# A change to a kernel

A Trainium2 kernel in raw Bass. Each change is traced through the code before it is run; then its result is given, and at the end why.

## The inputs

From the reference program:

~~~python
D_MODEL = 1024
BATCH = 1
SEQ = 128
DEPTH = 2
DEC_BATCH = 1
DEC_SEQ = 256
PAST_LEN = 128
GRID_W = 64
N_MIXERS = 2
N_DIFF = (DEPTH + 1) // 2
N_MLA = DEPTH // 2
N_MOD = 9
D_FF = 2816
DIFF_HEADS = 8
DIFF_HD = 64
DIFF_VD = 2 * DIFF_HD
MLA_HEADS = 16
MLA_NOPE = 64
MLA_ROPE = 32
MLA_QK = MLA_NOPE + MLA_ROPE
MLA_VD = 64
Q_RANK = 768
KV_RANK = 256
ROPE_THETA = 10000.0
EPS = 1e-6
Q_BLOCK = 128
DIFF_SCALE = DIFF_HD ** -0.5
MLA_SCALE = MLA_QK ** -0.5
kernel_name = "diffmla_macaron_adaln_prefix_step"
~~~

The reference program's inputs, by name, type and shape:

~~~text
x_prompt: float32 [1, 128, 1024]
x_sample: float32 [1, 256, 1024]
c: float32 [1, 1024]
cache_diff_k: float32 [1, 1, 128, 8, 2, 64]
cache_diff_v: float32 [1, 1, 128, 8, 128]
cache_mla_ckv: float32 [1, 1, 128, 256]
cache_mla_kpe: float32 [1, 1, 128, 32]
c_ctx: float32 [1024]
w_mod: float32 [2, 1024, 9216]
b_mod: float32 [2, 9216]
norm_g: float32 [2, 3, 1024]
ffn_w_in: float32 [2, 2, 1024, 5632]
ffn_w_out: float32 [2, 2, 2816, 1024]
diff_w_qkv: float32 [1, 1024, 3072]
diff_q_norm: float32 [1, 64]
diff_k_norm: float32 [1, 64]
diff_lambda: float32 [1, 4, 64]
diff_subln: float32 [1, 128]
diff_w_o: float32 [1, 1024, 1024]
mla_w_down: float32 [1, 1024, 1056]
mla_q_a_norm: float32 [1, 768]
mla_kv_a_norm: float32 [1, 256]
mla_w_q_up: float32 [1, 768, 1536]
mla_w_kv_up: float32 [1, 256, 2048]
mla_q_norm: float32 [1, 96]
mla_k_norm: float32 [1, 96]
mla_w_o: float32 [1, 1024, 1024]
~~~

## The kernel

This version passes the check below. Parts that the changes do not touch are left out, as marked.

~~~python
import math
from contextlib import ExitStack
import concourse.bass as bass
from concourse import mybir
import numpy as np
F32 = mybir.dt.float32
F32R = mybir.dt.float32r
ALU = mybir.AluOpType
ACT = mybir.ActivationFunctionType
AX = mybir.AxisListType
D = 1024
FF = 2816
P = 128
KD = D // P
KF = FF // P
T = 384
# ... lines 17 to 20 left out
NB = T // P
EPS = 1e-6
DEPTH = 2
DIFF_HEADS, DIFF_HD, DIFF_VD = 8, 64, 128
MLA_HEADS, NOPE, ROPE, MLA_VD = 16, 64, 32, 64
QK = NOPE + ROPE
Q_RANK, KV_RANK = 768, 256
DIFF_SCALE = DIFF_HD ** -0.5
# ... lines 29 to 37 stand in the diff
_n = 0
for _name, _i, _count, _width in _ORDER:
    PHASE[_name, _i] = (_n, _count, _width)
    _n += _count
PANELS = _n
SLOTS = 3
# ... lines 44 to 60 left out
PANEL = [(name, i, width) for name, i, count, width in _ORDER for _ in range(count)]
# ... lines 62 to 68 left out
def build_step(nc, d, o):
    ctx = ExitStack()
    with ctx:
        def sem(name):
            return ctx.enter_context(nc.semaphore(name))
        def sb(name, shape, dt=F32, where=ctx):
            return where.enter_context(nc.sbuf_tensor(name, shape, dt))
# ... lines 76 to 82 left out
        h_hi, h_lo = hx_hi[:, :, 0:T], hx_lo[:, :, 0:T]
# ... lines 84 to 103 left out
        ident = sb("ident", [P, P])
# ... lines 105 to 116 left out
        gm = sb("gm", [P, 2, QK])
        gmT = sb("gmT", [QK, 2])
        kgain = sb("kgain", [QK, 1])
        subg = sb("subg", [P, 2])
        gdown = sb("gdown", [P, KD])
        lamp = sb("lamp", [P, 4, DIFF_HD])
        lamt = sb("lamt", [P, 2, DIFF_HD])
# ... lines 124 to 132 stand in the diff
        wm = sb("wm", [P, WM_SLOTS, D], where=ffn)
        mod_prod = sb("mod_prod", [P, D], where=ffn)
# ... lines 135 to 168 left out
        with ExitStack() as part:
            mv_all = sb("mv_all", [P, 4, D], where=part)
            mqT = sb("mqT", [QK, MLA_HEADS, T], where=part)
            kpe = sb("kpe", [P, 4, ROPE], where=part)
            kpg = sb("kpg", [P, 4, ROPE], where=part)
            kps = sb("kps", [P, 4, ROPE], where=part)
            kpss = sb("kpss", [P, 4], where=part)
# ... lines 176 to 183 left out
            mkT = sb("mkT", [P, MLA_HEADS, 4 * P], where=part)
            with ExitStack() as part2:
# ... lines 186 to 192 stand in the diff
                maT = sb("maT", [P, 4, ROW], where=part2)
        mkT_flat = mkT[:].rearrange("p h t -> p (h t)")
        cn = mkT_flat[:, 0:NB * D].rearrange("p (b c) -> p b c", b=NB)
        cks = mkT_flat[:, NB * D:NB * (D + KV_RANK)].rearrange("p (b c) -> p b c", b=NB)
# ... lines 197 to 207 left out
        ps = ctx.enter_context(nc.psum_tensor("ps", [P, 8, ROW], F32))
# ... lines 209 to 211 left out
        params_in = sem("params_in")
# ... lines 213 to 219 left out
        panel_used = sem("panel_used")
# ... lines 221 to 293 left out
        oT_ready = sem("oT_ready")
        oT_hi = sem("oT_hi")
# ... lines 296 to 310 stand in the diff
        x_last = sem("x_last")
        mkheads = sem("mkheads")
        cn_done = sem("cn_done")
# ... lines 314 to 316 left out
        kpe_ready = sem("kpe_ready")
# ... lines 318 to 351 left out
        HALF = 1024
        RAW = 2
        HALF_NO = {n: i for i, n in enumerate((0, 1, 2, PHASE["out", 0][0] + 2 * KD + 1, PHASE["wo", 0][0] + 1,
                                               PHASE["wo", 0][0] + 3, PHASE["in", 1][0] + 3, PHASE["in", 2][0] + 3,
# ... lines 356 to 362 stand in the diff
                on_act = k % 2 == 0 if n in DEFER else n in PLAIN and k == 1
                CTX_COUNT[n, k] = (on_act, 1 + sum(1 for a, _ in CTX_COUNT.values() if a == on_act))
# ... lines 365 to 375 left out
        def temp(n, k):
            return hn[:, k % 3, :] if n in DEFER else hf[:, k % 4, :]
# ... lines 378 to 384 stand in the diff
                     19: 0, 9: 6, 10: 7, 11: 6, 20: 7, 21: 6, 22: 7, 23: 6, 24: 7, 25: 7, 26: 7, 27: 7}
        TURN_FREE = {20: 10, 21: 11, 22: 20, 23: 21, 24: 22, 25: 24, 26: 25, 27: 26}
        TURN_COUNT = {t: i + 1 for i, t in enumerate(TURN_BANK)}
        DVE_TURNS = (8, 13, 17, 19)
        ACT_TURNS = tuple(t for t in TURN_BANK if t not in DVE_TURNS)
        CORE_TURNS = {1: (20, 21), 2: (22, 23), 3: (24,), 4: (25,), 5: (26,), 6: (27,)}
        def qpanel(c, kh):
# ... lines 392 to 409 left out
        V_PARTS = ((0, 0), (1, 0), (0, 1), (2, 0), (1, 1), (2, 1))
# ... lines 411 to 444 left out
        def _(sp):
            def load(n, name, i, at):
                slot, width = n % SLOTS, PHASE[name, i][2]
                if n >= SLOTS:
                    sp.wait_ge(panel_used, n - SLOTS + 1)
                sp.dma_start(w_raw[:, slot, 0:width], src_of(name, i)[at]).then_inc(w_loaded[slot], 16)
# ... lines 451 to 493 left out
        def _(pool):
            nc.gpsimd.memset(condT, 0.0).then_inc(condT_zero, 1)
            nc.gpsimd.memset(ident[:], 0.0).then_inc(pool_consts, 1)
# ... lines 497 to 514 left out
        def _(act):
            def high(n):
                name, i, width = PANEL[n]
                slot = n % SLOTS
                act.wait_ge(w_loaded[slot], 16 * (n // SLOTS + 1))
                if n >= SLOTS:
                    act.wait_ge(panel_used, n - SLOTS + 1)
                nc.scalar.activation(w_hi[:, slot, 0:width], w_raw[:, slot, 0:width], ACT.Copy).then_inc(w_hi_done, 1)
            def high_of(name, i, k):
                high(PHASE[name, i][0] + k)
            def high_half(n, half):
                slot = n % SLOTS
                act.wait_ge(w_loaded[slot], 16 * (n // SLOTS + 1))
                if n >= SLOTS:
                    act.wait_ge(panel_used, n - SLOTS + 1)
                cols = half_cols(n, half)
                nc.scalar.activation(w_hi[:, slot, cols], w_raw[:, slot, cols], ACT.Copy).then_inc(
# ... lines 532 to 551 left out
            def norm(n, layer, part):
# ... lines 553 to 555 left out
                for b in range(NB):
                    blk = slice(b * P, (b + 1) * P)
# ... lines 558 to 648 left out
            def ffn_in(f, start=0):
                base = PHASE["in", f][0]
                for m in range(start, KF):
                    if m > 0:
                        high(base + m + 2)
                    act.wait_ge(panel_used, base + m + 1)
                    nc.scalar.activation(sg[:, m % 2, :], ps[:, bank_pair(m), 0:T], ACT.Silu).then_inc(silu_done, 1)
                    act.wait_ge(prod_ready, KF * f + m + 1)
                    nc.scalar.activation(g_hi[:, m, :], prod[:, m % 2, :], ACT.Copy).then_inc(g_hi_done, 1)
# ... lines 658 to 687 left out
            def diff():
                U = 2 * DIFF_HEADS
                base = PHASE["qkv", 0][0]
                def exps(u):
                    act.wait_ge(nm_ready, u + 1)
                    for j, (qb, at, slots) in enumerate(pieces(u)):
                        cols = slice(at, at + len(slots) * P)
# ... lines 695 to 699 left out
                def head_squares(c):
                    b0 = 3 * (c % 2)
                    act.wait_ge(panel_used, base + 2 * c + 2)
# ... lines 703 to 709 left out
                def evac_turn(i):
                    act.wait_ge(tr_ready, i + 1)
                    nc.scalar.activation(ddst(TURN_SEQ[i]), ps[:, 6 + i % 2, :].rearrange("p (h t) -> p h t", h=4),
                                         ACT.Copy).then_inc(tr_done, 1)
                def values_of(half, blk, bank):
                    nc.scalar.activation(v_all[:, 1 + blk, half * ROW:(half + 1) * ROW], ps[:, bank, :],
                                         ACT.Copy).then_inc(v_done, 1)
                def evac_aT(u):
# ... lines 718 to 721 left out
                    nc.scalar.activation(aT[:, u % 2, 0:n], ps[:, 6, 0:n], ACT.Copy).then_inc(at_done, 1)
# ... lines 723 to 756 left out
                act.wait_ge(panel_used, base + 10)
# ... lines 758 to 765 left out
                for u in range(U + 3):
# ... lines 767 to 774 left out
                    elif u == 8:
                        act.wait_ge(v_block, 2)
                        values_of(1, 1, V_BANK[1])
                        act.wait_ge(panel_used, base + 12)
# ... lines 779 to 785 left out
                    if u == U - 1:
                        high_of("wo", 0, 2)
# ... lines 788 to 790 left out
                        exps(u + 2)
                out_head(DIFF_HEADS - 1)
# ... lines 793 to 799 stand in the diff
                    nc.scalar.activation(h_hi[:, j, :], ps[:, C_BANK[j], 0:T], ACT.Copy,
                                         scale=gdown[:, j:j + 1]).then_inc(cT_hi, 1)
                def q_squares(c):
                    b0 = 3 * (c % 2)
                    act.wait_ge(panel_used, qpanel(c, 1) + 1)
# ... lines 805 to 815 left out
                def key_squares(half):
                    if half:
                        act.wait_ge(last_keys, 1)
                    else:
                        act.wait_ge(panel_used, kvpanel(0, 0) + 1)
# ... lines 821 to 825 left out
                def key_roots(half):
                    act.wait_ge(mred_done, 5 + half)
                    nc.scalar.activation(rms[:, 0:32], ssq[:, 0:32], ACT.Sqrt, bias=epsc[:, 0:1],
                                         scale=1.0 / QK).then_inc(mrms_done, 1)
                def values(half, slot):
                    if slot < 3:
                        act.wait_ge(kv_values, 3 * half + slot + 1)
                    else:
                        act.wait_ge(panel_used, kvpanel(1, half) + 1)
                    nc.scalar.activation(mv_all[:, slot, half * ROW:(half + 1) * ROW], ps[:, V_BANKS[half][slot], :],
                                         ACT.Copy).then_inc(mv_done, 1)
                def evac(t):
                    act.wait_ge(mtr_ready, TURN_COUNT[t])
                    src = ps[0:QK, TURN_BANK[t], :].rearrange("p (h t) -> p h t", h=4)
                    if t < 12:
                        nc.scalar.activation(mdst(t), src, ACT.Copy).then_inc(mtr_act, 1)
                    else:
                        act.wait_ge(kgain_ready, 1)
                        nc.scalar.activation(mdst(t), src, ACT.Copy, scale=kgain[:, 0:1]).then_inc(mtr_act, 1)
# ... lines 845 to 860 stand in the diff
                act.wait_ge(latent_sq, 1)
                nc.scalar.activation(kvstd[:], dss[:, :, 2], ACT.Sqrt, bias=epsc[:, 0:1],
                                     scale=1.0 / KV_RANK).then_inc(kvstd_ready, 1)
# ... lines 864 to 913 left out
                def exps(u):
# ... lines 915 to 917 left out
                    for j, (qb, at, slots) in enumerate(mla_pieces(u)):
                        cols = slice(at, at + len(slots) * P)
# ... lines 920 to 922 left out
                def evac_aT(u):
# ... lines 924 to 927 left out
                    nc.scalar.activation(maT[:, u % 4, 0:n], ps[:, 4 + u % 2, 0:n], ACT.Copy).then_inc(mat_done, 1)
# ... lines 929 to 939 left out
                high_of("wo", 1, 1)
                high_of("wo", 1, 2)
            for dst, name in ((bmod, "b_mod"), (norm_g, "norm_g")):
                act.dma_start(dst[:], d[name]).then_inc(small_in, 16)
            first_norm()
# ... lines 945 to 951 stand in the diff
            norm(1, 0, 1)
            act.wait_ge(panel_used, PHASE["qkv", 0][0])
# ... lines 954 to 965 left out
            act.wait_ge(panel_used, PHASE["down", 0][0])
            act.wait_ge(mod_step, 2 * (MODS - FIRST_MODS))
            act.dma_start(cck[:], d["cache_ckv"]).then_inc(mla_in, 16)
            act.dma_start(kpe[:, 0, :], d["cache_kpe"]).then_inc(mla_in, 16)
# ... lines 970 to 975 left out
        def _(v):
# ... lines 977 to 979 left out
            def low(n):
                width = PANEL[n][2]
                slot = n % SLOTS
                v.wait_ge(w_hi_done, n + 1)
                nc.vector.tensor_tensor(w_lo[:, slot, 0:width], w_raw[:, slot, 0:width],
                                        w_hi[:, slot, 0:width].bitcast(F32), ALU.subtract).then_inc(w_lo_done, 1)
            def low_of(name, i, k):
                low(PHASE[name, i][0] + k)
            def low_half(n, half):
                slot = n % SLOTS
                cols = half_cols(n, half)
# ... lines 991 to 994 left out
                nc.vector.tensor_tensor(w_lo[:, slot, cols], w_raw[:, slot, cols],
                                        w_hi[:, slot, cols].bitcast(F32), ALU.subtract).then_inc(
# ... lines 997 to 1032 left out
            def invert(n):
                v.wait_ge(ss_ready, n + 1)
                nc.vector.tensor_scalar(var[:], ps[:, 6, T:T + NB], 1.0 / D, EPS, ALU.mult, ALU.add).then_inc(var_ready, 1)
# ... lines 1036 to 1047 left out
            def context(n, k, shift):
                v.wait_ge(h_tmp, lat_val(n, k))
                nc.vector.tensor_scalar(temp(n, k)[:, CTX], temp(n, k)[:, CTX], gmul[:, k, 0:1],
                                        modc[:, shift + k, 0:1], ALU.mult, ALU.add).then_inc(h_ctx, 1)
            def h_low(n, k):
                v.wait_ge(h_hi_done, lat_val(n, k))
                nc.vector.tensor_tensor(h_lo[:, k, :], temp(n, k), h_hi[:, k, :].bitcast(F32),
                                        ALU.subtract).then_inc(h_lo_done, 1)
            def first_norm():
                v.wait_ge(pool_consts, 3)
                nc.vector.tensor_reduce(pick, ident[:].rearrange("p (g c) -> p c g", g=4)[:, 0:2, :], AX.X,
                                        ALU.add).then_inc(pick_ready, 1)
                for k in range(1, KD):
# ... lines 1061 to 1063 left out
                    nc.vector.tensor_tensor(sqacc[:], squares_all[:, 0, :] if k == 1 else sqacc[:],
                                            squares_all[:, k, :], ALU.add).then_inc(sq_added, 1)
# ... lines 1066 to 1142 left out
            def shift_columns(n, layer, part):
                shift = 72 * layer + 24 * part
                hi, lo = xg_of(n)
# ... lines 1146 to 1149 left out
            def xg_low(n, k):
                hi, lo = xg_of(n)
                v.wait_ge(xg_hi_done, xg_val(n, k))
                for s, seg in SEGS:
                    ins = nc.vector.scalar_tensor_tensor(lo[:, k, seg], x[:, k, seg], gmul[:, k, s:s + 1],
# ... lines 1155 to 1163 left out
            def late_norm(f, n, layer, part):
# ... lines 1165 to 1181 left out
                for m in range(2):
                    v.wait_ge(silu_done, KF * f + m + 1)
                    for s, seg in SEGS:
                        ins = nc.vector.scalar_tensor_tensor(prod[:, m, seg], prod[:, m, seg],
# ... lines 1186 to 1197 left out
            def update(k, bank, final=False):
                for s, seg in reversed(SEGS):
                    ins = nc.vector.scalar_tensor_tensor(x[:, k, seg], ps[:, bank, seg], gres[:, k, s:s + 1],
# ... lines 1201 to 1248 left out
            def wo(l, after, late):
# ... lines 1250 to 1253 left out
                if l == 0:
# ... lines 1255 to 1258 left out
                    v.wait_ge(panel_used, base + 2)
# ... lines 1260 to 1267 left out
                for j in range(0 if l else 2, 4):
                    for b in range(2):
# ... lines 1270 to 1276 left out
                        else:
                            v.wait_ge(panel_used, base + j + 1)
# ... lines 1279 to 1285 left out
            def step(ins):
                count[0] += 1
                ins.then_inc(dve, 1)
                v.wait_ge(dve, count[0])
            def rope(X, groups, half, off, blk):
                r = 4 * half
                cos = ropes[:, 0, blk, off:off + r].unsqueeze(1).to_broadcast([P, groups, r])
                sin = ropes[:, 1, blk, off:off + r].rearrange("p (c h f) -> p c h f", c=2, h=2)
                a1 = t1[:, 0:groups, 0:r]
                b1 = t2[:, 0:groups, 0:r]
                X4 = X.rearrange("p g (c h f) -> p g c h f", c=2, h=2)
                B4 = b1.rearrange("p g (c h f) -> p g c h f", c=2, h=2)
                nc.vector.tensor_tensor(a1, X, cos, ALU.mult)
                for h in range(2):
                    sh = sin[:, :, h, :].unsqueeze(1).to_broadcast([P, groups, 2, half])
                    ins = nc.vector.tensor_tensor(B4[:, :, :, h, :], X4[:, :, :, 1 - h, :], sh, ALU.mult)
                step(ins)
                step(nc.vector.tensor_tensor(X, a1, b1, ALU.add))
            def diff():
                step(nc.vector.tensor_scalar(gq[:, 0, :], gq[:, 0, :], DIFF_SCALE, None, ALU.mult))
                step(nc.vector.tensor_scalar(subg[:], subg[:], 1.0 - LAM_INIT, None, ALU.mult))
                for c in range(4):
# ... lines 1308 to 1311 left out
                    nc.vector.tensor_reduce(ssq[:, 0:24].rearrange("p (b g) -> p b g", b=NB),
                                            sq3[:].rearrange("p b (g e) -> p b g e", g=8), AX.X,
                                            ALU.add).then_inc(red_done, 1)
# ... lines 1315 to 1327 left out
                    for b in range(NB):
                        t8 = to[:, b, :].rearrange("p (g e) -> p g e", g=8)
                        g8 = gq[:, is_k, :].unsqueeze(1).to_broadcast([P, 8, DIFF_HD])
                        ins = nc.vector.tensor_tensor(t8, t8, g8, ALU.mult)
# ... lines 1332 to 1347 left out
                def mix(u):
# ... lines 1349 to 1355 left out
                    for j, (qb, at, slots) in enumerate(pieces(u)):
                        cols = slice(at, at + len(slots) * P)
                        ins = nc.vector.scalar_tensor_tensor(a[:, u % 2, cols], e[:, u % 3, 1, cols],
# ... lines 1359 to 1369 left out
                def out_variance(h):
# ... lines 1371 to 1373 left out
                    nc.vector.scalar_tensor_tensor(ovar[:, h % 2, :], oss[:, h % 2, :], 1.0 / DIFF_VD, esq[:, h % 2, :], ALU.mult,
                                                   ALU.add).then_inc(ovar_ready, 1)
                def out_low(h):
                    v.wait_ge(oT_hi, h + 1)
                    hi, lo = wo_from(0, h)
                    nc.vector.scalar_tensor_tensor(lo, ps[:, 6, 0:T], subg[:, 0:1], hi.bitcast(F32), ALU.mult,
                                                   ALU.subtract).then_inc(oT_lo, 1)
# ... lines 1381 to 1384 left out
                for u in range(U + 3):
# ... lines 1386 to 1399 left out
                    if u == 4:
                        low_of("wo", 0, 0)
                    elif u == 15:
                        low_of("wo", 0, 2)
# ... lines 1404 to 1411 stand in the diff
                                                         accum_out=dss[:, b, n:n + 1])
                if n < 2:
                    step(ins)
                else:
                    ins.then_inc(latent_sq, 1)
            def rope_heads(t4):
                cos = ropes[:, 0, :, 64:64 + ROPE].unsqueeze(2).to_broadcast([P, 2, 4, ROPE])
                X = t4[:, 0:2, :, NOPE:QK]
# ... lines 1420 to 1422 left out
                for b in range(2):
# ... lines 1424 to 1426 left out
                    for h in range(2):
                        sh = sin[:, :, h, :].unsqueeze(1).to_broadcast([P, 4, 2, 8])
                        ins = nc.vector.tensor_tensor(B4[:, :, :, h, :], X4[:, :, :, 1 - h, :], sh, ALU.mult)
                step(ins)
                return nc.vector.tensor_tensor(X, a1, b1, ALU.add)
            def mla():
# ... lines 1433 to 1439 left out
                nc.vector.tensor_tensor(cck_lo[:], cck[:], cck_hi[:].bitcast(F32), ALU.subtract).then_inc(cck_step, 1)
                def rest(j):
                    v.wait_ge(cT_hi, j + 1)
                    nc.vector.scalar_tensor_tensor(h_lo[:, j, :], ps[:, C_BANK[j], 0:T], gdown[:, j:j + 1],
                                                   h_hi[:, j, :].bitcast(F32), ALU.mult,
                                                   ALU.subtract).then_inc(cT_lo, 1)
                def q_sums(c):
                    v.wait_ge(msq_done, c + 1)
                    nc.vector.tensor_reduce(ssq[:, 0:12].rearrange("p (b g) -> p b g", b=NB),
                                            msq3[:, :, 0:T].rearrange("p b (g e) -> p b g e", g=4), AX.X,
                                            ALU.add).then_inc(mred_done, 1)
# ... lines 1451 to 1467 left out
                def key_sums(half):
# ... lines 1469 to 1472 left out
                    nc.vector.tensor_tensor(s4, s4, kpss[:].unsqueeze(2).to_broadcast([P, 4, 8]),
                                            ALU.add).then_inc(mred_done, 1)
# ... lines 1475 to 1483 left out
                def key_rope(half):
                    for b in range(4):
                        ins = nc.vector.tensor_tensor(mkn(half, b)[:, :, NOPE:QK],
                                                      kpg[:, b, :].unsqueeze(1).to_broadcast([P, 8, ROPE]),
                                                      r4[:, b, :].unsqueeze(2).to_broadcast([P, 8, ROPE]), ALU.mult)
                    ins.then_inc(mkheads, 1)
                def evac(t):
                    v.wait_ge(mtr_ready, TURN_COUNT[t])
                    src = ps[0:QK, TURN_BANK[t], :].rearrange("p (h t) -> p h t", h=4)
                    if t < 12:
                        nc.vector.tensor_copy(mdst(t), src).then_inc(mtr_dve, 1)
# ... lines 1495 to 1517 stand in the diff
                nc.vector.tensor_scalar(qeps[:], dtot[:], EPS / Q_RANK, EPS * EPS, ALU.mult,
                                        ALU.add).then_inc(qeps_ready, 1)
# ... lines 1520 to 1523 left out
                step(nc.vector.reciprocal(kvr[:], kvstd[:]))
                nc.vector.tensor_tensor(cks, cn[:, :, Q_RANK:D], kvr[:].unsqueeze(2).to_broadcast([P, NB, KV_RANK]),
# ... lines 1526 to 1531 stand in the diff
                q_scaled(0)
                low(qpanel(2, 0))
# ... lines 1534 to 1569 left out
                def scale(u):
# ... lines 1571 to 1575 left out
                    for j, (qb, at, slots) in enumerate(mla_pieces(u)):
                        cols = slice(at, at + len(slots) * P)
# ... lines 1578 to 1584 left out
                for u in range(U + 6):
# ... lines 1586 to 1597 left out
                    if u >= 9 and u % 4 == 1:
# ... lines 1599 to 1601 left out
                        nc.vector.tensor_copy(h_hi[:, pr, :], ps[:, bank, 0:T]).then_inc(mo_hi, 1)
                        v.wait_ge(mo_hi, pr + 1)
                        nc.vector.tensor_tensor(h_lo[:, pr, :], ps[:, bank, 0:T],
                                                h_hi[:, pr, :].bitcast(F32), ALU.subtract).then_inc(mo_lo, 1)
                v.wait_ge(out_done, 48)
                low_of("wo", 1, 1)
                low_of("wo", 1, 2)
# ... lines 1609 to 1621 stand in the diff
            wo(0, (0, 2), 2)
            late_norm(1, 2, 0, 2)
# ... lines 1624 to 1635 left out
        def _(pe):
            def mm3(out, l_hi, l_lo, r_hi, r_lo, first, last):
                nc.tensor.matmul(out, l_hi, r_hi, start=first, stop=False)
                nc.tensor.matmul(out, l_hi, r_lo, start=False, stop=False)
                return nc.tensor.matmul(out, l_lo, r_hi, start=False, stop=last)
# ... lines 1641 to 1682 left out
            def ffn_in(f, n):
# ... lines 1684 to 1689 left out
                def early(m, k):
                    hi, lo = xg_of(n)
# ... lines 1692 to 1695 left out
                if n in DEFER:
# ... lines 1697 to 1704 left out
                    mm.then_inc(panel_used, 1)
# ... lines 1706 to 1710 left out
                    mm.then_inc(panel_used, 1)
                else:
# ... lines 1713 to 1743 left out
                    def tile(m, k, half):
# ... lines 1745 to 1753 left out
                        if half and k == KD - 1:
                            mm.then_inc(panel_used, 1)
# ... lines 1756 to 1811 left out
                for m in range(2, KF):
# ... lines 1813 to 1821 left out
                    mm.then_inc(panel_used, 1)
            def ffn_out(f):
                base = PHASE["out", f][0]
                rb = RES_BASE["out", f]
                kh = KF // 2
                for dc in range(KD):
                    if dc >= 2:
                        pe.wait_ge(x_done, rb + dc - 1)
                    for half in range(2):
                        n = base + 2 * dc + half
                        pe.wait_ge(w_lo_done, n + 1)
                        for k in range(kh):
                            if dc == 0 and (k == 0 or half and k == kh - 1):
                                pe.wait_ge(g_ready, KF * f + (kh if not half else KF - 1 if k == 0 else KF))
                            mm = mm3(ps[:, 6 + dc % 2, 0:T], *w_tile(n % SLOTS, k), g_hi[:, kh * half + k, :],
                                     g_lo[:, kh * half + k, :], half == 0 and k == 0, half == 1 and k == kh - 1)
                        mm.then_inc(panel_used, 1)
# ... lines 1839 to 1844 left out
            def wo(layer, parts=None, done=0):
                base = PHASE["wo", layer][0]
                rb = RES_BASE["wo", layer]
                for j in range(done, 4):
# ... lines 1849 to 1855 left out
                    if j % 2 == 0:
# ... lines 1857 to 1860 left out
                        mm.then_inc(panel_used, 1)
                    else:
                        for b in range(2):
# ... lines 1864 to 1868 left out
                            mm.then_inc(out_ready if b == 0 else panel_used, 1)
                if layer == 0:
                    pe.wait_ge(x_done, rb + 6)
            def project(n, kh, per, width, hk, banks, first, last, waits=None, fresh=None, beside=None):
                for kk in range(per):
                    k = hk + kh * per + kk
                    if waits is not None:
                        pe.wait_ge(waits[0], waits[1] + kh * per + kk)
# ... lines 1877 to 1883 stand in the diff
                            pe.wait_ge(blk_hi, at)
                            nc.tensor.matmul(out, h_hi[:, k, cols], hi, start=True, stop=False)
                            nc.tensor.matmul(out, h_hi[:, k, cols], lo, start=False, stop=False)
                            pe.wait_ge(blk_lo, at)
                            mm = nc.tensor.matmul(out, h_lo[:, k, cols], hi, start=False, stop=False)
                        else:
                            mm = mm3(out, h_hi[:, k, cols], h_lo[:, k, cols], *w_tile(n % SLOTS, kk, width),
                                     first and kk == 0, last and kk == per - 1)
                    if kk == per - 1:
                        mm.then_inc(panel_used, 1)
                    if beside is not None:
                        for t in beside.get(kh * per + kk, ()):
                            turn_heads(t)
                return mm
            def turn_heads(t):
# ... lines 1899 to 1905 left out
                for h in range(4):
# ... lines 1907 to 1911 left out
                    mm = nc.tensor.transpose(ps[:, 6 + i % 2, h * P:(h + 1) * P], src, ident[:])
                mm.then_inc(tr_ready, 1)
            def diff():
                base = PHASE["qkv", 0][0]
                for c in range(5):
                    if c >= 2:
                        pe.wait_ge(proj_free, c - 1)
# ... lines 1919 to 1925 stand in the diff
                    h = u // 2
                    if u == 0:
# ... lines 1928 to 1974 left out
                def value_part(i):
                    blk, kh = V_PARTS[i // 2]
# ... lines 1977 to 1983 left out
                    cols = slice(blk * P, (blk + 1) * P)
# ... lines 1985 to 1988 left out
                    if i in (7, 11):
                        mm.then_inc(panel_used, 1)
                    elif i in (5, 9):
                        mm.then_inc(v_block, 1)
                def out_part(j, k):
# ... lines 1994 to 2001 left out
                    if k == KD - 1:
                        mm.then_inc(panel_used, 1)
# ... lines 2004 to 2046 left out
                out_part(1, 7)
            def mla():
                down = PHASE["down", 0][0]
# ... lines 2050 to 2056 stand in the diff
                        src = cn[:, b, j * P:(j + 1) * P] if j < 6 else cks[:, b, (j - 6) * P:(j - 5) * P]
                        mm = nc.tensor.transpose(ps[:, C_BANK[j], b * P:(b + 1) * P], src, ident[:])
                    mm.then_inc(cT_ready, 1)
                def q_part(c, kh, kk):
                    k = 3 * kh + kk
                    n = qpanel(c, kh)
                    if kk == 0:
                        pe.wait_ge(w_lo_done, n + 1)
# ... lines 2065 to 2070 stand in the diff
                    if kk == 2:
                        mm.then_inc(panel_used, 1)
                def up(part, half, slot):
# ... lines 2074 to 2082 left out
                def turn_of(t):
                    for i in range(4):
                        if t < 12:
                            src = mq[:, (t // 3) % 2, t % 3, i * QK:(i + 1) * QK]
                        else:
                            g, slot = divmod(t - 12, 4)
                            src = mkn(g // 2, slot)[:, 4 * (g % 2) + i, :]
                        mm = nc.tensor.transpose(ps[0:QK, TURN_BANK[t], i * P:(i + 1) * P], src, ident[:])
# ... lines 2091 to 2119 stand in the diff
                    q_part(0, 1, kk)
                pe.wait_ge(cks_ready, 1)
                latent_turns(6)
                latent_turns(7)
# ... lines 2124 to 2128 left out
                for slot in range(4):
                    if slot >= 2:
                        pe.wait_ge(mv_done, slot - 1)
                    up(1, 0, slot).then_inc(kv_values if slot < 3 else panel_used, 1)
# ... lines 2133 to 2163 left out
                mm.then_inc(panel_used, 1)
# ... lines 2165 to 2178 left out
                up(1, 1, 3).then_inc(panel_used, 2)
# ... lines 2180 to 2279 left out
        half = r // 4
# ... lines 2281 to 2290 left out
def kernel(x_prompt, x_sample, c, cache_diff_k, cache_diff_v, cache_mla_ckv, cache_mla_kpe, c_ctx,
# ... lines 2292 to 2296 left out
    A = np.asarray
# ... lines 2298 to 2302 left out
    both = np.stack([A(diff_w_o)[0], A(mla_w_o)[0]])
    arrays = {
        "xT": tokens.reshape(T, KD, P).transpose(2, 1, 0),
        "cond": every(np.stack([A(c_ctx), A(c)[0]]), 2, D),
        "b_mod": np.broadcast_to(A(b_mod).reshape(DEPTH * 72, P).T[:, :, None], (P, DEPTH * 72, 2)),
        "norm_g": np.broadcast_to(A(norm_g).reshape(6, KD, P).transpose(2, 0, 1)[..., None], (P, 6, KD, 2)),
        "condT": np.stack([A(c_ctx).reshape(D), A(c)[0].reshape(D)]).reshape(2, KD, P).transpose(2, 1, 0),
        "w_mod_first": A(w_mod)[0][:, 0:2 * D].reshape(KD, P, 2, KD, P).transpose(3, 1, 0, 2, 4).reshape(KD, P, KD, 2 * P),
        "w_mod": A(w_mod).reshape(DEPTH, D, 72, P).transpose(0, 2, 3, 1).reshape(MODS, P, D)[FIRST_MODS:],
        "w_in": A(ffn_w_in).reshape(4, KD, P, 2, KF, P).transpose(0, 4, 2, 3, 1, 5).reshape(4, KF, P, 16 * P),
        "w_out": A(ffn_w_out).reshape(4, 2, KF // 2, P, KD, P).transpose(0, 4, 1, 3, 2, 5)
# ... lines 2314 to 2321 stand in the diff
        "ropes": rope_table(),
        "gq": every(np.stack([A(diff_q_norm)[0], A(diff_k_norm)[0]]), 2, DIFF_HD),
        "gmT": np.stack([A(mla_q_norm)[0], A(mla_k_norm)[0]]).T,
        "gm": every(np.stack([A(mla_q_norm)[0], A(mla_k_norm)[0]]), 2, QK),
        "subg": np.broadcast_to(A(diff_subln)[0][:, None], (P, 2)),
        "gdown": np.concatenate([A(mla_q_a_norm)[0], A(mla_kv_a_norm)[0]]).reshape(KD, P).T,
# ... lines 2328 to 2345 left out
~~~

## The check

Each version is built for the chip and then run in the instruction-level simulator with its race detector on. The run must end, and the outputs must be finite and agree with the reference within bounds. A version can fail by a data race, a semaphore race, a deadlock, NaN or inf, wrong values, a read of memory that it has not written, or a refusal by the build. The simulator fills memory that was never written with NaN and refuses most reads of bytes that still belong to an earlier tile.

## Change 1, to the kernel above

~~~diff
--- before.py
+++ after.py
@@ -29,9 +29,10 @@
 MLA_SCALE = QK ** -0.5
 LAM_INIT = 0.8 - 0.6 * math.exp(-0.3 * 0)
 ROW = 512
+DOWN = (Q_RANK + KV_RANK + ROPE) // 3
 _ORDER = [("in", 0, KF, 16 * P), ("out", 0, 2 * KD, 11 * P), ("qkv", 0, 12, 4 * ROW), ("wo", 0, 4, 16 * P),
           ("in", 1, KF, 16 * P), ("out", 1, 2 * KD, 11 * P), ("in", 2, KF, 16 * P), ("out", 2, 2 * KD, 11 * P),
-          ("down", 0, 4, 4 * ROW), ("qup", 0, 4, 3 * T), ("kvup", 0, 1, 2 * ROW), ("qup", 1, 4, 3 * T),
+          ("down", 0, 6, 4 * DOWN), ("qup", 0, 4, 3 * T), ("kvup", 0, 1, 2 * ROW), ("qup", 1, 4, 3 * T),
           ("kvup", 1, 3, 2 * ROW), ("wo", 1, 4, 16 * P),
           ("in", 3, KF, 16 * P), ("out", 3, 2 * KD, 11 * P)]
 PHASE = {}
@@ -124,9 +125,6 @@
         lams = sb("lams", [P, 2])
         lame = sb("lame", [P, 2])
         neglam = sb("neglam", [P, 2])
-        kpw = sb("kpw", [P, KD, ROPE])
-        kpw_hi = sb("kpw_hi", [P, KD, ROPE], F32R)
-        kpw_lo = sb("kpw_lo", [P, KD, ROPE], F32R)
         early = ExitStack()
         cond = sb("cond", [P, 2, D], where=early)
         ffn = ExitStack()
@@ -186,7 +184,6 @@
                 mk0 = sb("mk0", [P, 4, 8, QK], where=part2)
                 mq = sb("mq", [P, 2, NB, T], where=part2)
                 ckvo = sb("ckvo", [P, 2, P], where=part2)
-                kpT = sb("kpT", [ROPE, T], where=part2)
             with ExitStack() as part2:
                 me = sb("me", [P, 4, ROW], where=part2)
                 ma = sb("ma", [P, 2, ROW], where=part2)
@@ -296,15 +293,11 @@
         oT_lo = sem("oT_lo")
         ovar_ready = sem("ovar_ready")
         orin_ready = sem("orin_ready")
-        kpw_done = sem("kpw_done")
         latent_sq = sem("latent_sq")
         kvstd_ready = sem("kvstd_ready")
         cks_ready = sem("cks_ready")
         ckv_out = sem("ckv_out")
         qeps_ready = sem("qeps_ready")
-        kpe_prod = sem("kpe_prod")
-        kpT_ready = sem("kpT_ready")
-        kpe_turned = sem("kpe_turned")
         mproj_free = sem("mproj_free")
         kv_values = sem("kv_values")
         last_keys = sem("last_keys")
@@ -356,7 +349,7 @@
                                                PHASE["out", 2][0] + 2 * KD + 1, PHASE["wo", 1][0],
                                                PHASE["in", 3][0] + 3))}
         def half_cols(n, half):
-            return slice(HALF * half + (RAW * P if n < 2 else 0), HALF * half + HALF)
+            return slice(HALF * half + (RAW * P if n < 2 else 0), min(HALF * half + HALF, PANEL[n][2]))
         CTX_COUNT = {}
         for n in range(6):
             for k in range(1 if n in PLAIN else 0, KD):
@@ -378,7 +371,8 @@
         def bank_pair(m):
             return (0, 4, 2)[m % 3]
         RES_BASE = {ph: KD * n for n, ph in enumerate(residuals)}
-        C_BANK = (0, 1, 2, 6, 6, 7, 6, 7)
+        C_BANK = (0, 1, 3, 4, 6, 7, 6, 7)
+        DOWN_BANKS = ((0, 1, 2), (3, 4, 5), (6, 7, 2))
         K_BANKS = ((0, 1, 2, 6), (3, 4, 5, 7))
         V_BANKS = ((6, 7, 6, 7), (3, 4, 0, 1))
         TURN_BANK = {0: 6, 1: 7, 2: 6, 3: 7, 4: 6, 5: 7, 6: 2, 7: 6, 8: 0, 12: 1, 13: 2, 14: 6, 15: 0, 16: 1, 17: 2, 18: 6,
@@ -793,7 +787,7 @@
             def mla():
                 def rounded(j):
                     act.wait_ge(cT_ready, j + 1)
-                    act.wait_ge(panel_used, PHASE["down", 0][0] + (3 if j < 4 else 4))
+                    act.wait_ge(panel_used, PHASE["down", 0][0] + (5 if j < 4 else 6))
                     if j >= 6:
                         nc.scalar.activation(ckvo[:, j - 6, :], ps[:, C_BANK[j], CTX], ACT.Copy,
                                              scale=gdown[:, j:j + 1]).then_inc(ckv_out, 1)
@@ -845,16 +839,20 @@
                 down = PHASE["down", 0][0]
                 high_of("down", 0, 3)
                 act.wait_ge(panel_used, down + 2)
-                nc.scalar.activation(cn[:, :, 0:ROW], ps[:, 0:3, :], ACT.Copy).then_inc(cn_done, 1)
+                nc.scalar.activation(cn[:, :, 0:DOWN], ps[:, 0:3, 0:DOWN], ACT.Copy).then_inc(cn_done, 1)
+                high_of("down", 0, 4)
+                high_of("down", 0, 5)
+                act.wait_ge(panel_used, down + 4)
+                nc.scalar.activation(cn[:, :, DOWN:2 * DOWN], ps[:, 3:6, 0:DOWN], ACT.Copy).then_inc(cn_done, 1)
                 high(qpanel(0, 0))
                 for j in range(4):
                     rounded(j)
                 high(qpanel(1, 0))
-                act.wait_ge(kpe_ready, 1)
+                act.wait_ge(panel_used, down + 6)
+                nc.scalar.activation(cn[:, 2, 2 * DOWN:D], ps[:, 2, 0:D - 2 * DOWN], ACT.Copy).then_inc(cn_done, 1)
+                nc.scalar.activation(cn[:, 0:2, 2 * DOWN:D], ps[:, 6:8, 0:D - 2 * DOWN], ACT.Copy).then_inc(cn_done, 1)
+                act.wait_ge(kpe_ready, 2)
                 act.dma_start(o["new_kpe"], kpe[:, 3, :]).then_inc(out_done, 16)
-                act.wait_ge(panel_used, down + 4)
-                nc.scalar.activation(cn[:, :, ROW:Q_RANK], ps[:, 3:6, 0:Q_RANK - ROW], ACT.Copy).then_inc(cn_done, 1)
-                nc.scalar.activation(cn[:, :, Q_RANK:D], ps[:, 3:6, Q_RANK - ROW:ROW], ACT.Copy).then_inc(cn_done, 1)
                 high(qpanel(0, 1))
                 rounded(4)
                 rounded(5)
@@ -945,7 +943,7 @@
             act.wait_ge(cond_in, 16)
             nc.scalar.activation(cond[:], cond[:], ACT.Silu).then_inc(cond_ready, 1)
             for dst, name in ((ropes, "ropes"), (gq, "gq"), (gm, "gm"), (gmT, "gmT"), (subg, "subg"), (gdown, "gdown"),
-                              (lamp, "lamp"), (kpw, "kpw")):
+                              (lamp, "lamp")):
                 act.dma_start(dst[:], d[name]).then_inc(params_in, 16)
             ffn_in(0)
             ffn_out(0)
@@ -1404,8 +1402,8 @@
                 out_low(DIFF_HEADS - 2)
                 out_low(DIFF_HEADS - 1)
             def square_latent(n):
-                lo, hi = ((0, ROW), (ROW, Q_RANK), (Q_RANK, D))[n]
-                v.wait_ge(cn_done, n + 1)
+                lo, hi = ((0, DOWN), (DOWN, Q_RANK), (Q_RANK, D))[n]
+                v.wait_ge(cn_done, 1 if n == 0 else 4)
                 for b in range(NB):
                     src = cn[:, b, lo:hi]
                     ins = nc.vector.scalar_tensor_tensor(msq3[:, b, 0:hi - lo], src, 1.0, src, ALU.mult, ALU.mult,
@@ -1495,23 +1493,16 @@
                     else:
                         nc.vector.tensor_scalar(mdst(t), src, kgain[:, 0:1], None, ALU.mult).then_inc(mtr_dve, 1)
                 low_of("down", 0, 3)
-                v.wait_ge(kpe_prod, 1)
-                nc.vector.tensor_copy(kpT[:], ps[0:ROPE, 6, 0:T]).then_inc(kpT_ready, 1)
                 square_latent(0)
+                low_of("down", 0, 4)
+                low_of("down", 0, 5)
                 low(qpanel(0, 0))
-                v.wait_ge(kpe_turned, 1)
-                nc.vector.tensor_copy(kpe[:, 1:4, :], ps[:, 7, 0:NB * ROPE].rearrange("p (b r) -> p b r", b=NB)
-                                      ).then_inc(kpe_ready, 1)
                 for j in range(4):
                     rest(j)
-                v.wait_ge(kpe_ready, 1)
-                step(nc.vector.tensor_tensor(kps[:], kpe[:], kpe[:], ALU.mult))
-                step(nc.vector.tensor_reduce(kpss[:], kps[:], AX.X, ALU.add))
-                step(nc.vector.tensor_tensor(kpg[:], kpe[:],
-                                             gm[:, 1, NOPE:QK].unsqueeze(1).to_broadcast([P, 4, ROPE]), ALU.mult))
-                for b in range(2):
-                    rope(kpg[:, 1 + b:2 + b, :], 1, 8, 64, b)
                 low(qpanel(1, 0))
+                v.wait_ge(panel_used, PHASE["down", 0][0] + 6)
+                nc.vector.tensor_copy(kpe[:, 3, :], ps[:, 2, D - 2 * DOWN:DOWN]).then_inc(kpe_ready, 1)
+                nc.vector.tensor_copy(kpe[:, 1:3, :], ps[:, 6:8, D - 2 * DOWN:DOWN]).then_inc(kpe_ready, 1)
                 square_latent(1)
                 square_latent(2)
                 step(nc.vector.tensor_tensor(dtot[:], dss[:, :, 0], dss[:, :, 1], ALU.add))
@@ -1526,6 +1517,13 @@
                                         ALU.mult).then_inc(cks_ready, 1)
                 low(qpanel(1, 1))
                 low(kvpanel(1, 0))
+                v.wait_ge(kpe_ready, 2)
+                step(nc.vector.tensor_tensor(kps[:], kpe[:], kpe[:], ALU.mult))
+                step(nc.vector.tensor_reduce(kpss[:], kps[:], AX.X, ALU.add))
+                step(nc.vector.tensor_tensor(kpg[:], kpe[:],
+                                             gm[:, 1, NOPE:QK].unsqueeze(1).to_broadcast([P, 4, ROPE]), ALU.mult))
+                for b in range(2):
+                    rope(kpg[:, 1 + b:2 + b, :], 1, 8, 64, b)
                 q_sums(0)
                 rest(6)
                 rest(7)
@@ -1609,13 +1607,10 @@
             first_norm()
             v.wait_ge(cond_ready, 1)
             ffn_in(0)
-            v.wait_ge(params_in, 128)
+            v.wait_ge(params_in, 112)
             nc.vector.tensor_tensor(lamt[:], lamp[:, 0::2, :], lamp[:, 1::2, :], ALU.mult).then_inc(lam_step, 1)
             v.wait_ge(lam_step, 1)
             nc.vector.tensor_reduce(lams[:], lamt[:], AX.X, ALU.add).then_inc(lam_step, 1)
-            nc.vector.tensor_copy(kpw_hi[:], kpw[:]).then_inc(kpw_done, 1)
-            v.wait_ge(kpw_done, 1)
-            nc.vector.tensor_tensor(kpw_lo[:], kpw[:], kpw_hi[:].bitcast(F32), ALU.subtract).then_inc(kpw_done, 1)
             ffn_out(0, 0, 0, (0, 1))
             norm(1, 0, 1)
             diff()
@@ -1877,7 +1872,7 @@
                     if fresh is not None and k:
                         pe.wait_ge(h_lo_done, h_val(fresh, k))
                     for blk in range(NB):
-                        out, cols = ps[:, banks + blk, 0:width], slice(blk * P, (blk + 1) * P)
+                        out, cols = ps[:, banks[blk], 0:width], slice(blk * P, (blk + 1) * P)
                         if fresh is not None and k == 0:
                             at = NB * PLAIN[fresh] + blk + 1
                             hi, lo = w_tile(n % SLOTS, kk, width)
@@ -1919,7 +1914,8 @@
                     for kh in range(2):
                         n = base + 2 * c + kh
                         pe.wait_ge(w_lo_done, n + 1)
-                        project(n, kh, 4, ROW, 0, 3 * (c % 2), kh == 0, kh == 1, fresh=1 if c == 0 else None,
+                        project(n, kh, 4, ROW, 0, tuple(range(3 * (c % 2), 3 * (c % 2) + 3)), kh == 0, kh == 1,
+                                fresh=1 if c == 0 else None,
                                 beside=SIDE_TURNS.get(c))
                 U = 2 * DIFF_HEADS
                 def scores(u):
@@ -2050,7 +2046,7 @@
                 def project_down(c, kh):
                     n = down + 2 * c + kh
                     pe.wait_ge(w_lo_done, n + 1)
-                    project(n, kh, 4, ROW, 0, 3 * c, kh == 0, kh == 1,
+                    project(n, kh, 4, DOWN, 0, DOWN_BANKS[c], kh == 0, kh == 1,
                             fresh=4 if c == 0 else None)
                 def latent_turns(j):
                     for b in range(NB):
@@ -2065,6 +2061,9 @@
                     if c == 0:
                         pe.wait_ge(cT_lo, max(k + 1, 3))
                     for blk in range(NB):
+                        if c == 0 and k == 0 and blk == 2:
+                            pe.wait_ge(cn_done, 3)
+                            pe.wait_ge(kpe_ready, 1)
                         cols = slice(blk * P, (blk + 1) * P)
                         mm = mm3(ps[:, 3 * (c % 2) + blk, 0:T], h_hi[:, k, cols], h_lo[:, k, cols],
                                  *w_tile(n % SLOTS, kk, T), k == 0, k == 5)
@@ -2091,29 +2090,23 @@
                     mm.then_inc(mtr_ready, 1)
                 project_down(0, 0)
                 project_down(0, 1)
-                pe.wait_ge(kpw_done, 2)
-                for k in range(KD):
-                    mm = mm3(ps[0:ROPE, 6, 0:T], kpw_hi[:, k, :], kpw_lo[:, k, :], h_hi[:, k, :], h_lo[:, k, :],
-                             k == 0, k == KD - 1)
-                mm.then_inc(kpe_prod, 1)
                 project_down(1, 0)
-                pe.wait_ge(kpT_ready, 1)
-                for blk in range(NB):
-                    mm = nc.tensor.transpose(ps[:, 7, blk * ROPE:(blk + 1) * ROPE], kpT[:, blk * P:(blk + 1) * P],
-                                             ident[0:ROPE, 0:ROPE])
-                mm.then_inc(kpe_turned, 1)
+                project_down(1, 1)
                 pe.wait_ge(cn_done, 1)
-                for j in range(4):
-                    latent_turns(j)
-                project_down(1, 1)
+                latent_turns(0)
+                latent_turns(1)
+                project_down(2, 0)
+                pe.wait_ge(cn_done, 2)
+                latent_turns(2)
+                latent_turns(3)
+                project_down(2, 1)
                 for kk in range(3):
                     q_part(0, 0, kk)
-                pe.wait_ge(cn_done, 2)
+                pe.wait_ge(cn_done, 4)
+                pe.wait_ge(kpe_ready, 2)
                 pe.wait_ge(cT_lo, 4)
                 latent_turns(4)
-                pe.wait_ge(kpe_ready, 1)
                 latent_turns(5)
-                pe.wait_ge(cn_done, 3)
                 for kk in range(3):
                     q_part(1, 0, kk)
                 for kk in range(3):
@@ -2314,8 +2307,7 @@
                   .reshape(4, 2 * KD, P, 11 * P),
         "w_qkv": A(diff_w_qkv)[0].reshape(2, 4, P, 6, ROW).transpose(3, 0, 2, 1, 4).reshape(12, P, 4 * ROW),
         "w_o": both.reshape(2, KD, P, 4, 2, P).transpose(0, 3, 2, 4, 1, 5).reshape(2, 4, P, 16 * P),
-        "w_down": A(mla_w_down)[0, :, :D].reshape(2, 4, P, 2, ROW).transpose(3, 0, 2, 1, 4).reshape(4, P, 4 * ROW),
-        "kpw": A(mla_w_down)[0, :, D:].reshape(KD, P, ROPE).transpose(1, 0, 2),
+        "w_down": A(mla_w_down)[0].reshape(2, 4, P, 3, DOWN).transpose(3, 0, 2, 1, 4).reshape(6, P, 4 * DOWN),
         "w_qup": A(mla_w_q_up)[0].reshape(2, 3, P, 4, T).transpose(3, 0, 2, 1, 4)
                   .reshape(8, P, 3 * T)[[0, 2, 1, 3, 4, 5, 6, 7]],
         "w_kvup": kv,
~~~

### Trace

1. Hunks in order.
- `DOWN = (768+256+32)//3 = 352`. Phase "down" becomes 6 panels of 1408 columns, and every later panel number rises by 2.
- `kpw`, `kpw_hi`, `kpw_lo`, `kpT` and semaphores `kpw_done`, `kpe_prod`, `kpT_ready`, `kpe_turned` go.
- `half_cols` is clipped to the panel width.
- `C_BANK` becomes (0,1,3,4,6,7,6,7); `DOWN_BANKS` is new.
- ACT: `rounded` thresholds 5/6; four `cn` copies; `kpe_ready` 2.
- `kpw` DMA goes; `params_in` 128 becomes 112.
- DVE: `square_latent` ranges and waits, `low` for down 4 and 5, two `kpe` copies, key-position arithmetic moved later.
- PE: `project` takes a bank tuple; `q_part` gains two waits; the down section is reordered.
- Host: `w_down` is packed whole.

2. Host packing. `[1024,1056]` reshapes to (2,4,128,3,352), transposes to (3,2,128,4,352), and becomes (6,128,1408). Panel 2c+kh holds rows 512kh to 512kh+511 and columns 352c to 352c+351. `project` uses k = 4kh+kk and `w_tile(n % SLOTS, kk, width)` with width 352, which matches. The third group holds columns 704..1055: 320 latent columns, then 32 key columns.

3. Half panels. `HALF_NO` contains `PHASE["out", 2][0] + 2 * KD + 1`, which is down+1. Its second half would now be 1024:2048 in a 1408-wide panel. `min(HALF * half + HALF, PANEL[n][2])` gives 1024:1408, so no stale column is read. The SP load list is left out.

4. Does the longer panel chain close a cycle? Call the first down panel d. ACT: `high` of d+3 needs `panel_used` d+1; the first `cn` copy needs d+2; `high` of d+4 needs d+2, of d+5 needs d+3; the second copy needs d+4; qpanel(0,0) = d+6 needs d+4. DVE lowers d+3, squares after `cn_done` 1, then lowers d+4, d+5, d+6. PE needs `w_lo_done` d+4 for (1,1), d+5 for (2,0), d+6 for (2,1). Each producer waits only on panels PE has already passed. `w_hi_done` and `w_lo_done` rise in panel order.

5. Middle of the chain. PE waits `cn_done` 1, does turns 0 and 1, then (2,0), then `cn_done` 2, turns 2 and 3, then (2,1). ACT's `rounded(0..3)` wait `cT_ready` 1..4 and d+5, which (2,0) supplies. `high(qpanel(1,0))`, d+7, also needs d+5. DVE's `rest(0..3)` follow `cT_hi`, then `low(d+7)`, then d+6. PE can finish (2,1) without these. The chain runs.

6. Are turn sources complete? Turns 0 and 1 read `cn` columns 0:256, inside 0:352. Turn 2 reads 256:384, crossing 352, and follows `cn_done` 2. Turn 3 ends at 512. Turns 4 and 5 reach 768, past 704, and follow `pe.wait_ge(cn_done, 4)`. No unwritten column is reached.

7. Is `h_hi` overwritten while projections still read it? (2,0) reads k 0..3 and (2,1) reads 4..7. `rounded(j<4)` waits d+5 and `rounded(4..)` waits d+6. `h_lo` follows through `cT_hi`.

8. PSUM writers.
- (0,*) uses 0,1,2 and (1,*) uses 3,4,5. Turns 0 and 1 rewrite 0 and 1 after `cn_done` 1.
- (2,0) writes 6, 7, 2; bank 2 was read by copy 1. Banks 6 and 7 were already overwritten in this stretch by the removed kpw product and its transposes; their earlier readers precede the normalized input. On PE, the removed waits on `kpw_done` and `kpT_ready` stood before the removed product and its transposes.
- Turns 2 and 3 rewrite 3 and 4 after `cn_done` 2.

9. `q_part(0,0,0)` writes banks 0,1,2. `cT_lo` at least 3 means `rest(0)` and `rest(1)` have finished with 0 and 1. Bank 2 still holds the third group of block 2. The wait before blk 2 is `cn_done` 3, the ACT copy of bank 2, and `kpe_ready` 1, the DVE copy of bank 2. Each semaphore has one incrementing engine. Turn 4 into bank 6 follows `cn_done` 4, `kpe_ready` 2 and `cT_lo` 4. `q_part(1,0)` into 3,4,5 comes after the same `cT_lo` 4, and bank 5 was emptied at `cn_done` 2.

10. Can ACT and DVE meet in one bank? Both wait `panel_used` d+6. ACT then reads `ps[:, 2, 0:320]` and `ps[:, 6:8, 0:320]`; DVE reads `ps[:, 2, 320:352]` and `ps[:, 6:8, 320:352]`. Nothing orders the pairs. The Trainium skill's PSUM page says that two engines in one bank and quadrant collide on the chip, reads against reads included, even at disjoint columns. This is a real chip hazard. The check is a simulator with a race detector; these are reads of disjoint bytes with no writer, and no byte changes with their order. Whether the detector counts reads as a bank conflict is not shown. This stays open.

11. Key values. `kpe[:, 3]` comes from bank 2, which is block 2; `kpe[:, 1:3]` from 6 and 7, blocks 0 and 1. Shapes are [P,32] and [P,2,32]. The `new_kpe` DMA waits `kpe_ready` 2. `kps`, `kpss`, `kpg` and the ropes move after `low(kvpanel(1, 0))`. On DVE, the printed consumers `key_sums` and `key_rope` are called after `q_sums(0)`; exact call sites are left out. Each dependent pair is separated by `step`.

12. Squares. Widths are 352, 416 and 256; `msq3` previously took 512. n=0 waits `cn_done` 1, the others 4. `dss` 0 and 1 still sum to the 768 query columns. The latent variance uses 768:1024.

13. `params_in`: the ACT tuple now has 7 entries, so 112 is the full count. Any other waiter is left out. The diff's printed `project` calls, in attention and down, both pass tuples. SBUF use falls.

14. Weighing. No missing write, cycle or unordered write appears on the printed lines. The riskiest new access is the reuse of bank 2 by `q_part(0,0,0)`, closed by `pe.wait_ge(cn_done, 3)` and `pe.wait_ge(kpe_ready, 1)`. The remaining danger is the unordered ACT and DVE reads of banks 2, 6 and 7, which would be reported as a bank conflict if reads count. The forecast is a pass, with B the alternative.

Verdict before the run: it passes the check (chance of passing: 66 in 100).

### Result

The version failed with a data race.

~~~text
PsumBankConflict: PSUM bank conflict (core 0): Activation READ(ps) and the earlier DVE READ(ps) both use PSUM bank 2, partitions 0-31, and nothing orders them: the earlier instruction is DVE instruction #1052 and engine Activation is only synchronized with DVE instructions through #1045.
Prior Instruction I-5094 : DVE TensorCopy wait:S[panel_used]>=136 out=[dt.float32@kpe_set+96:[[128, 128], [1, 32]]] in=[dt.float32@ps_set+1344:[[4096, 128], [1, 32]]]  update:S[kpe_ready]++1
Current Instruction I-2158 : ACT Activation wait:S[panel_used]>=136 out=[dt.float32@mkT_set+2752:[[8192, 128], [1, 320]]] in=[dt.float32@ps_set+1024:[[4096, 128], [1, 320]], 0, 1, 0] func=ActivationFunctionType.Copy  update:S[cn_done]++1
~~~

## Trying a fix

Step 10 found it. In bank 2, Activation I-2158 reads columns 0:320 and DVE I-5094 reads 320:352; both wait only `panel_used` 136. Banks 6 and 7 share the slip. A repair must order both pairs; DVE can wait `cn_done` 4, which `square_latent(1)` needs anyway.

~~~diff
--- before.py
+++ after.py
@@ -1502,4 +1502,5 @@
                 low(qpanel(1, 0))
                 v.wait_ge(panel_used, PHASE["down", 0][0] + 6)
+                v.wait_ge(cn_done, 4)
                 nc.vector.tensor_copy(kpe[:, 3, :], ps[:, 2, D - 2 * DOWN:DOWN]).then_inc(kpe_ready, 1)
                 nc.vector.tensor_copy(kpe[:, 1:3, :], ps[:, 6:8, D - 2 * DOWN:DOWN]).then_inc(kpe_ready, 1)
~~~

`cn_done` reaches 4 only after ACT has read bank 2 and then banks 6 and 7, so both DVE copies follow both ACT reads. ACT waits for `kpe_ready` only after those copies, and PE has already passed panel d+6, so no cycle forms. The new wait allocates nothing. A second fault hidden behind the first, likely in the moved key arithmetic or left-out lines, is the main risk; a pass is more likely. Chance of passing: 80 in 100.

The patched version passed the check.

The run confirms that with both DVE copies behind the ACT copies the check finds no further fault; the patched version was not run on a chip. The patch cures the fault with slightly more order than needed: `cn_done` 4 also holds the bank 2 copy until ACT has read banks 6 and 7, giving up that overlap. A wait for `cn_done` 3 there and 4 before the second copy would also order both pairs.

## Why change 1 failed

The rule comes from the Trainium skill's PSUM page: two engines may not use one bank and quadrant at once, read against read included.

In the kernel before the change, `kpT` and `kpe` were copied from banks 6 and 7 while the `cn` copies read banks 0 to 5, so these copies shared no bank.

A chip would be exposed too: if the reads overlap, the page gives `PSUM_COLLISION`, status 1004 and mostly wrong read data.

The trace in hindsight. Step 10 had the fault, then left it open because "Whether the detector counts reads as a bank conflict is not shown". The trace leaned on there being "no writer". The PSUM page it cited says that reads against reads collide even at disjoint columns. The check's list names a data race without saying whether two such reads count as one, so the page weighed toward a failure but did not by itself settle the check's verdict. Step 14 then ranked bank 2's reuse by `q_part` first, a risk that two printed waits close, and forecast a pass.

Step 8's claim that earlier readers of banks 6 and 7 precede the normalized input quotes no line. Step 11 states an order for `key_sums` and `key_rope` whose call sites it admits are not printed. The panel counts of steps 4 and 5 recount correctly.

To carry over. When a change lets two of TensorE, ScalarE and VectorE use one PSUM bank in the same 32-partition quadrant, check that something orders the two accesses: disjoint columns, or the absence of a writer, do not make them safe.
